# A change to a kernel

A Trainium2 kernel in Tile for eight cores. Each change is traced through the code before it is run; then its result is given, and at the end why.

## The inputs

From the reference program:

~~~python
D_MODEL = 2048
BATCH = 1
SEQ = 256
DEPTH = 1
GRID_W = 64
CTX_LEN = 256
RET_HEADS = 8
RET_DK = 128
RET_DV = 128
RET_CHUNK = 128
RET_W = RET_HEADS * RET_DV
MLA_HEADS = 8
MLA_Q_LORA = 512
MLA_KV_LORA = 256
MLA_NOPE = 128
MLA_ROPE = 64
MLA_DV = 128
MLA_W = MLA_HEADS * MLA_DV
Q_BLOCK = 128
MIX_W = RET_W + MLA_W
IN_SIZES = (RET_HEADS * RET_DK, RET_HEADS * RET_DK, RET_W, RET_W, MLA_Q_LORA, MLA_KV_LORA, MLA_ROPE)
IN_W = sum(IN_SIZES)
N_GROUPS = 4
EXPERTS_PER_GROUP = 8
TOP_K = 2
D_EXPERT = 512
ROPE_BASE = 10000.0
EPS = 1e-6
DEEPNORM_ALPHA = (2.0 * DEPTH) ** 0.25
DEEPNORM_BETA = (8.0 * DEPTH) ** -0.25
F32 = jnp.float32
kernel_name = 'hybrid_retention_mla_hmoe_diffusion_block'
~~~

## The kernel

This version passes the check below. Parts that the changes do not touch are left out, as marked.

~~~python
import numpy as np
from concourse import mybir
from contextlib import ExitStack
import concourse.bass as bass
from concourse.kernels.custom_comms.mesh import (
    tile_mesh_allgather_device as allgather, tile_mesh_alltoall_device as alltoall)
G = [list(range(8))]
ALL = ("core_a", "core_b", "hbm")
BF, F16, F32 = mybir.dt.bfloat16, mybir.dt.float16, mybir.dt.float32
AF = mybir.ActivationFunctionType
OP = mybir.AluOpType
EPS = 1e-6
ALPHA = 2.0 ** 0.25
D = 2048
C = 64
RING = 20
def input_shard_spec():
    ex = (None, ("core_a", "core_b"), "hbm", None, None)
    return {
        "expert_w_gate": ex, "expert_w_up": ex, "expert_w_down": ex,
        "w_uq": (None, None, ALL), "w_ukv": (None, None, ALL),
        "ret_decay": (None, None, ALL), "ret_gn_w": (None, ALL),
    }
def rope_tables():
    pos = np.arange(256)
    rows, cols = pos // 64, pos % 64
    def table(width):
        half = width // 2
        fr = 10000.0 ** (-np.arange(0, half, 2, dtype=np.float32) / half)
        cs, sn = [], []
        for p in (rows, cols):
            a = p[:, None].astype(np.float32) * fr[None].astype(np.float32)
            cs += [np.cos(a)]
            sn += [np.sin(a)]
        return np.concatenate(cs, 1), np.concatenate(sn, 1)
# ... lines 36 to 39 left out
def kernel(tc, ins, outs):
    nc = tc.nc
    V, A, P, T, S = nc.vector, nc.scalar, nc.gpsimd, nc.tensor, nc.sync
    out = outs[0]
    pid = S.partition_id()
# ... lines 45 to 61 left out
    with ExitStack() as top:
        sb = top.enter_context(tc.sbuf_pool(name="sb", bufs=1))
# ... lines 64 to 67 left out
        pa = pha.enter_context(tc.sbuf_pool(name="pa", bufs=1))
        p1 = phb.enter_context(tc.sbuf_pool(name="p1", bufs=1, side=right))
        def ps(dt=F32):
            return psp.tile([128, 512 if dt == F32 else 1024], dt, name="ps", tag="ps")
        bulk = []
        def load(o, i, ahead=3):
            ins_ = S.dma_start(out=o, in_=i)
            if len(bulk) >= ahead:
                tc.add_manual_dep(ins_.ins, bulk[-ahead].ins.name, mybir.DependencyInfo(
                    mybir.DependencyClass.Sync, mybir.DependencyReason.DATA), reason="pace")
            bulk.append(ins_)
            return ins_
        def load_ada(pool, part):
            ts = []
            for hf in range(2):
                t = pool.tile([128, 8, 256], BF, name="ada", tag="ada%d%d" % (part, hf) if pool is pa else "ew")
                src = ins["w_ada"][0, :, bass.ds(pid * 256 + 2048 * part, 256)].rearrange("(p k) c -> p k c", p=128)
                load(t[:], src[:, 8 * hf:8 * hf + 8, :])
                ts.append(t)
            return ts
        xc = pa.tile([64, 2048], BF, name="xc")
        for i, nm in enumerate(("x", "ctx")):
            for th in range(2):
                (S if i == 0 else A).dma_start(out=xc[32 * i + 16 * th:32 * i + 16 * th + 16, :],
                            in_=ins[nm][0, bass.ds((pid if i == 0 else pida) * 16 + 128 * th, 16), :])
        cc = sb.tile([128, 2, 16], BF, name="cc")
        k16 = sb.tile([128, 448], F16, name="k16")
        S.dma_start(out=k16[:], in_=c_f16[:, :])
        A.dma_start(out=cc[:, 0, :], in_=ins["c"].rearrange("o (p k) -> p (o k)", p=128))
        A.dma_start(out=cc[:, 1, :], in_=ins["c_ctx"].rearrange("(p k) -> p k", p=128))
        ropec = p1.tile([128, 2, 192], F32, name="ropec")
        A.dma_start(out=ropec[:], in_=c_rope[:, :, :])
        sel = sb.tile([32, 15, 128], F16, name="csel")
        A.dma_start(out=sel[:], in_=c_sel[:, :, :])
        brow = sb.tile([6, 256], BF, name="brow")
        S.dma_start(out=brow[:], in_=ins["b_ada"][0].rearrange("(j c) -> j c", j=6)[:, bass.ds(pid * 256, 256)])
        id16, tri16, blk16, iota16 = k16[:, 0:128], k16[:, 128:256], k16[:, 256:384], k16[:, 384:448]
        ada01 = [load_ada(pa, 0), load_ada(pa, 1)]
        wlx = pa.tile([128, 16, 104], BF, name="wlx")
        load(wlx[:], ins["w_in"][0, :, bass.ds(pid * 104 + 4096, 104)].rearrange("(k p) c -> p k c", p=128))
        wlc = pa.tile([128, 16, 40], BF, name="wlc")
        load(wlc[:], ins["w_in"][0, :, bass.ds(pid * 40 + 4608, 40)].rearrange("(k p) c -> p k c", p=128))
        wuq = p1.tile([128, 4, 192], BF, name="wuq")
        load(wuq[:], ins["w_uq"][0].rearrange("(p k) c -> p k c", p=128))
        wukv = p1.tile([128, 2, 256], BF, name="wukv")
        load(wukv[:], ins["w_ukv"][0].rearrange("(p k) c -> p k c", p=128))
        win = pa.tile([128, 16, 512], BF, name="win")
        for hf in range(2):
            for j in (0, 1, 2, 3):
                load(win[:, 8 * hf:8 * hf + 8, 128 * j:128 * j + 128],
                     ins["w_in"][0, 1024 * hf:1024 * hf + 1024, bass.ds(pid * 128 + 1024 * j, 128)].rearrange(
                         "(k p) c -> p k c", p=128))
        mhalf = sb.tile([128, 8], F32, name="mhalf")
        P.memset(mhalf[:], -0.5)
        dec = p1.tile([128, 2], BF, name="dec")
        P.dma_start(out=dec[:], in_=ins["ret_decay"].rearrange("a b c -> a (b c)").broadcast_to([128, 2]))
        nrm = p1.tile([128, 6], BF, name="nrm")
        P.dma_start(out=nrm[:, 0:4], in_=ins["mla_q_norm"][0].rearrange("(p k) -> p k", p=128))
        P.dma_start(out=nrm[:, 4:6], in_=ins["mla_kv_norm"][0].rearrange("(p k) -> p k", p=128))
        gnw = p1.tile([128, 128], BF, name="gnw")
        S.dma_start(out=gnw[:], in_=ins["ret_gn_w"].broadcast_to([128, 128]))
        lrow = sb.tile([4, 4, 512], BF, name="lrow")
        for i, nm in enumerate(("ln1_w", "ln1_b", "ln2_w", "ln2_b")):
            S.dma_start(out=lrow[:, i, :], in_=ins[nm][0].rearrange("(q c) -> q c", q=4))
        rb = sb.tile([32, 36], BF, name="rb")
        S.dma_start(out=rb[:, 0:4], in_=ins["router_group_b"][0:1, :].broadcast_to([32, 4]))
        S.dma_start(out=rb[:, 4:36], in_=ins["router_expert_b"].rearrange("o g e -> o (g e)").broadcast_to([32, 32]))
        one16 = sb.tile([128, 128], F16, name="one16")
        P.memset(one16[:], 1.0)
        dmat = p1.tile([128, 512], F32, name="dmat")
        P.iota(dmat[:].rearrange("p (a b) -> p a b", a=2), pattern=[[-128, 2], [1, 256]], base=0, channel_multiplier=-1,
               allow_small_or_imprecise_dtypes=True)
        rope = p1.tile([128, 2, 384], F32, name="rope")
        for th in range(2):
            for half, c0, o0 in ((32, 0, 0), (16, 128, 256)):
                n = 2 * half
                cv = ropec[:, th, c0:c0 + n].rearrange("p (h f) -> p h f", h=2)
                sv = ropec[:, th, c0 + n:c0 + 2 * n].rearrange("p (h f) -> p h f", h=2)
                cd = rope[:, th, o0:o0 + 2 * n].rearrange("p (h a f) -> p h a f", h=2, a=2)
                sd = rope[:, th, o0 + 2 * n:o0 + 4 * n].rearrange("p (h a f) -> p h a f", h=2, a=2)
                for a in range(2):
                    P.tensor_copy(cd[:, :, a, :], cv)
                P.tensor_scalar(out=sd[:, :, 0, :], in0=sv, scalar1=-1.0, scalar2=None, op0=OP.mult)
                P.tensor_copy(sd[:, :, 1, :], sv)
        id32 = sb.tile([128, 128], F32, name="id32")
        blk32 = sb.tile([128, 128], F32, name="blk32")
        V.tensor_copy(id32[:], id16)
        V.tensor_copy(blk32[:], blk16)
        def rstd(o, var_eps, n):
            P.tensor_tensor(out=o, in0=var_eps, in1=mhalf[:o.shape[0], 0:n], op=OP.pow)
        sc = pa.tile([128, 2, 16], F32, name="sc")
        sth = pa.tile([128, 2, 16], F32, name="sth")
        sh = sb.tile([128, 16, 2, 2], F16, name="sh")
        A.activation(out=sth[:], in_=cc[:], func=AF.Tanh, scale=0.5)
        st6 = pa.tile([64, 4, 6], F32, name="st6")
        for j in range(4):
            V.bn_stats(out=st6[:, j, :], in_=xc[:, 512 * j:512 * j + 512])
        mv = pa.tile([64, 4], F32, name="mv")
        V.bn_aggr(out=mv[:, 0:2], in_=st6[:])
        V.tensor_scalar(out=mv[:, 1:2], in0=mv[:, 1:2], scalar1=EPS, scalar2=None, op0=OP.add)
        rstd(mv[:, 2:3], mv[:, 1:2], 1)
        xn = pa.tile([64, 2048], F16, name="xn")
        xto = pa.tile([128, 16, 64], F16, name="xto")
        pt = ps(F16)
        for hf in range(2):
            hs = slice(1024 * hf, 1024 * hf + 1024)
# ... lines 174 to 178 left out
            if hf:
                V.tensor_copy(o_, pt[:, 512:1024])
            else:
                A.copy(out=o_, in_=pt[:, 0:512])
        xtg = pa.tile([128, 8, 16, 64], F16, name="xtg")
        V.scalar_tensor_tensor(out=sc[:], in0=sth[:], scalar=1.0, in1=cc[:], op0=OP.add, op1=OP.mult)
        V.tensor_scalar(out=sc[:], in0=sc[:], scalar1=0.5, scalar2=None, op0=OP.mult)
        V.tensor_copy(sh[:, :, 0, :].rearrange("p k s -> p s k"), sc[:])
        V.tensor_tensor(out=sh[:, :, 1, :].rearrange("p k s -> p s k"), in0=sc[:],
                        in1=sh[:, :, 0, :].rearrange("p k s -> p s k"), op=OP.subtract)
        pb_ = ps()
        for h in range(2):
            T.matmul(out=pb_[:, 6 * h:6 * h + 6], lhsT=brow[:, 128 * h:128 * h + 128], rhs=id16[:6, :6], start=True, stop=True)
        bcol = sb.tile([128, 6, 2], F32, name="bcol")
        V.tensor_copy(bcol[:].rearrange("p j h -> p h j"), pb_[:, 0:12].rearrange("p (h j) -> p h j", h=2))
        def ada_mm(dst, ts, h, n):
            for k in range(16):
                T.matmul(out=dst, lhsT=ts[k // 8][:, k % 8, 128 * h:128 * h + 128],
                         rhs=sh[:, k, :, 0:n], start=k == 0, stop=k == 15)
        mo = pa.tile([128, 2, 2, 2], F32, name="mo")
# ... lines 199 to 202 left out
        pmv = pm[:, 0:16].rearrange("p (j h l s) -> p j s h l", j=2, h=2, l=2)
        for j in range(2):
            if j:
                V.tensor_scalar(out=bcol[:, 1], in0=bcol[:, 1], scalar1=1.0, scalar2=None, op0=OP.add)
            V.tensor_tensor(out=mo[:, j], in0=pmv[:, j, :, :, 0], in1=bcol[:, j].unsqueeze(1).broadcast_to([128, 2, 2]), op=OP.add)
            V.tensor_tensor(out=mo[:, j], in0=mo[:, j], in1=pmv[:, j, :, :, 1], op=OP.add)
        modg = pa.tile([128, 8, 2, 2, 2], F32, name="modg")
        with tc.collective(replica_groups=G, shared_outs=[xtg[:], modg[:]], sems=2, stream="x") as cc_:
            i1 = cc_.remote_dma_broadcast_einops(xtg[:].rearrange("p r k t -> p r (k t)"), xto[:].rearrange("p k t -> p (k t)"),
                                                 remote_sem=cc_.sems[0], repeat="R p f -> S p R f")
            i2 = cc_.remote_dma_broadcast_einops(modg[:].rearrange("p r a b c -> p r (a b c)"),
                                                 mo[:].rearrange("p a b c -> p (a b c)"),
                                                 remote_sem=cc_.sems[1], repeat="R p f -> S p R f")
            cc_.wait_inc(cc_.sems[0], i1, acquire=[xtg[:]])
            cc_.wait_inc(cc_.sems[1], i2, acquire=[modg[:]])
        px = ps()
        for q in range(4):
            T.matmul(out=px[:], lhsT=sel[:, q], rhs=xc[0:32, 512 * q:512 * q + 512], start=q == 0, stop=q == 3)
        xa = sb.tile([128, 512], F32, name="xa")
        A.activation(out=xa[:], in_=px[:], func=AF.Copy, scale=ALPHA)
        KS = 128.0 ** -0.5
        lg = p1.tile([128, 6], F32, name="lg")
        V.scalar_tensor_tensor(out=lg[:, 0:2], in0=dec[:], scalar=-1.0, in1=dec[:], op0=OP.mult, op1=OP.min)
        A.activation(out=lg[:, 2:4], in_=lg[:, 0:2], func=AF.Exp)
        A.activation(out=lg[:, 2:4], in_=lg[:, 2:4], func=AF.Ln, bias=1.0)
        V.tensor_scalar(out=lg[:, 0:2], in0=dec[:], scalar1=0.0, scalar2=None, op0=OP.min)
        V.tensor_tensor(out=lg[:, 0:2], in0=lg[:, 0:2], in1=lg[:, 2:4], op=OP.subtract)
        nlg = p1.tile([128, 4], F32, name="nlg")
        V.tensor_scalar(out=nlg[:, 0:1], in0=lg[:, 1:2], scalar1=-1.0, scalar2=None, op0=OP.mult)
        V.tensor_scalar(out=nlg[:, 2:4], in0=lg[:, 0:2], scalar1=256.0, scalar2=None, op0=OP.mult)
        dk = p1.tile([128, 4, 256], F32, name="dk")
        dtmp = p1.tile([128, 512], F32, name="dtmp")
        dkc, dkx = dk[:, 0:2].rearrange("p a b -> p (a b)"), dk[:, 2:4].rearrange("p a b -> p (a b)")
        A.activation(out=dkc, in_=dmat[:], func=AF.Exp, scale=lg[:, 0:1], bias=nlg[:, 2:3])
        A.activation(out=dtmp[:], in_=dmat[:], func=AF.Exp, scale=nlg[:, 0:1], bias=nlg[:, 3:4])
        V.tensor_tensor(out=dkc, in0=dkc, in1=dtmp[:], op=OP.add)
        V.tensor_scalar(out=dkc, in0=dkc, scalar1=KS, scalar2=None, op0=OP.mult)
        for sgn in (0, 1):
            dd = p1.tile([128, 512], F32, name="dd", tag="dd")
            dm = p1.tile([128, 512], F32, name="dm", tag="dm")
            V.tensor_scalar(out=dd[:], in0=dmat[:], scalar1=0.0, scalar2=None, op0=OP.max if sgn == 0 else OP.min)
            A.activation(out=dd[:], in_=dd[:], func=AF.Exp, scale=lg[:, 0:1] if sgn == 0 else nlg[:, 0:1])
            V.tensor_scalar(out=dm[:], in0=dmat[:], scalar1=0.0, scalar2=KS, op0=OP.is_ge if sgn == 0 else OP.is_le, op1=OP.mult)
            V.tensor_tensor(out=dkx if sgn == 0 else dtmp[:], in0=dd[:], in1=dm[:], op=OP.mult)
        V.tensor_tensor(out=dkx, in0=dkx, in1=dtmp[:], op=OP.add)
        wuqf = p1.tile([128, 4, 192], F32, name="wuqf")
        wukvf = p1.tile([128, 2, 256], F32, name="wukvf")
        nrmf = p1.tile([128, 6], F32, name="nrmf")
        V.tensor_copy(nrmf[:], nrm[:])
        for k in range(4):
            V.tensor_scalar(out=wuqf[:, k], in0=wuq[:, k], scalar1=nrmf[:, k:k + 1], scalar2=None, op0=OP.mult)
        for k in range(2):
            V.tensor_scalar(out=wukvf[:, k], in0=wukv[:, k], scalar1=nrmf[:, 4 + k:5 + k], scalar2=None, op0=OP.mult)
        wv16 = p1.tile([128, 2, 128], F16, name="wv16")
        V.tensor_copy(wv16[:], wukvf[:, :, 128:256])
        xm = pa.tile([128, 16, 2, 256], F16, name="xm")
# ... lines 259 to 268 left out
                    (V if e_ == "V" else P).tensor_scalar(out=o_, in0=i_, scalar1=scl, scalar2=shf, op0=OP.mult, op1=OP.add)
        lat = pa.tile([128, 288], F32, name="lat")
# ... lines 271 to 276 left out
        for th in range(2):
            V.tensor_copy(lat[:, 104 * th:104 * th + 104], pl[th][:, 0:104])
            A.copy(out=lat[:, 208 + 40 * th:248 + 40 * th], in_=pl[2 + th][:, 0:40])
        lx = p1.tile([128, 2, 832], F32, name="lx", tag="lx")
        lc = p1.tile([128, 2, 320], F32, name="lc")
        cnk = p1.tile([128, 2048], F32, name="cnk", tag="t8a")
        cn = cnk[:, 0:1024].rearrange("p (a b) -> p a b", a=2)
        kn = cnk[:, 1024:2048].rearrange("p (a b) -> p a b", a=4)
        ckt = p1.tile([128, 2048], F32, name="ckt", tag="t8b")
        cnt = ckt[:, 0:1024].rearrange("p (a b) -> p a b", a=4)
        knt = ckt[:, 1024:2048].rearrange("p (a b) -> p a b", a=2)
        knt16 = p1.tile([128, 2, 512], F16, name="knt16")
        qp = p1.tile([128, 2, 64], F32, name="qp")
        kp = p1.tile([128, 2, 64], F32, name="kp")
        with tc.collective(replica_groups=G, shared_outs=[lx[:], lc[:]], sems=2, stream="l") as cc_:
            i1 = cc_.remote_dma_broadcast_einops(lx[:].rearrange("p h (r c) -> p h r c", r=8), lat[:, 0:208],
                                                 remote_sem=cc_.sems[0], repeat="R p (h c) -> S p h R c", sizes={"h": 2})
            i2 = cc_.remote_dma_broadcast_einops(lc[:].rearrange("p h (r c) -> p h r c", r=8), lat[:, 208:288],
                                                 remote_sem=cc_.sems[1], repeat="R p (h c) -> S p h R c", sizes={"h": 2})
            cc_.wait_inc(cc_.sems[0], i1, acquire=[lx[:]])
            cc_.wait_inc(cc_.sems[1], i2, acquire=[lc[:]])
        def do_rope(dst, src, th, n, nh, c0, s0):
            w = 4 * nh
            ct = rope[:, th, c0:c0 + w].unsqueeze(1).broadcast_to([128, n, w])
            t1 = p1.tile([128, 256], F32, name="rp1")
            t2 = p1.tile([128, 256], F32, name="rp2")
# ... lines 303 to 311 left out
        qkvg = [ps(), ps()]
        kvc = [ps(), ps()]
        for hf in range(2):
# ... lines 315 to 322 left out
        pha.close()
        ring = phr.enter_context(tc.sbuf_pool(name="ring", bufs=RING, reuse_waits="tile"))
        def wtile(shape):
            return ring.tile(shape, BF, name="ew", tag="ew")
        ada25 = [load_ada(ring, j) for j in (2, 3, 4, 5)]
        wo = p1.tile([128, 2, 2048], BF, name="wo")
        for j in range(2):
            load(wo[:, j, :], ins["w_o"][0, bass.ds(pid * 128 + 1024 * j, 128), :])
        rwg = sb.tile([128, 4, 4, 4], BF, name="rwg")
        rwe = sb.tile([128, 4, 4, 4, 8], BF, name="rwe")
# ... lines 333 to 335 left out
        ss = p1.tile([128, 6], F32, name="ss")
        junk = p1.tile([128, 512], F32, name="junk", tag="dm")
        junk2 = p1.tile([128, 512], F32, name="junk2", tag="dd")
# ... lines 339 to 346 left out
        V.tensor_scalar(out=ss[:, 0:2], in0=ss[:, 0:2], scalar1=1.0 / 512, scalar2=EPS, op0=OP.mult, op1=OP.add)
        rs = p1.tile([128, 6], F32, name="rs")
        rstd(rs[:, 0:2], ss[:, 0:2], 2)
        for th in range(2):
            do_rope(kp[:, th:th + 1], lx[:, th, 768:832].unsqueeze(1), th, 1, 16, 256, 320)
        V.tensor_scalar(out=ss[:, 2:6], in0=ss[:, 2:6], scalar1=1.0 / 256, scalar2=EPS, op0=OP.mult, op1=OP.add)
# ... lines 353 to 359 left out
        qk = p1.tile([128, 2, 2, 128], F16, name="qk")
        kc = p1.tile([128, 2, 128], F16, name="kc")
        vv = p1.tile([128, 4, 128], F16, name="vv")
        sg = p1.tile([128, 2, 128], F32, name="sg")
        tg = p1.tile([128, 2, 128], F32, name="tg")
        for th in range(2):
# ... lines 366 to 369 left out
        for th in range(2):
# ... lines 371 to 386 left out
        qpt = p1.tile([64, 256], F32, name="qpt")
        kpt = p1.tile([64, 512], F32, name="kpt")
        for th in range(2):
            T.transpose(out=ppk[:64, 128 * th:128 * th + 128], in_=lc[:, th, 256:320], identity=id32[:])
            T.transpose(out=ppk[:64, 256 + 128 * th:384 + 128 * th], in_=kp[:, th], identity=id32[:])
        A.copy(out=kpt[:], in_=ppk[:64])
        pqp = ps()
        for th in range(2):
# ... lines 395 to 397 left out
        for th in range(2):
            do_rope(qp[:, th:th + 1], pqp[:, 64 * th:64 * th + 64].unsqueeze(1), th, 1, 16, 256, 320)
        qn = p1.tile([128, 256], F32, name="qn")
# ... lines 401 to 404 left out
        kno = p1.tile([128, 512], F32, name="kno")
# ... lines 406 to 408 left out
        A.copy(out=kno[:], in_=pkn[:])
        for th in range(2):
# ... lines 411 to 414 left out
        for th in range(2):
# ... lines 416 to 418 left out
        for th in range(2):
# ... lines 420 to 422 left out
        qkt = p1.tile([128, 768], F16, name="qkt")
        A.copy(out=qkt[:], in_=pq[:, 0:768])
        pp = p1.tile([128, 2, 512], F16, name="pp")
        SCL = 192.0 ** -0.5
        psc = [ps(), ps()]
        mxs, pes = [], []
        for th in range(2):
            T.matmul(out=psc[th][:], lhsT=qn[:, 128 * th:128 * th + 128], rhs=kno[:], start=True, stop=False)
            T.matmul(out=psc[th][:], lhsT=qpt[:, 128 * th:128 * th + 128], rhs=kpt[:], start=False, stop=True)
            mx = p1.tile([128, 8], F32, name="mx", tag="mx%d" % th)
            V.tensor_reduce(out=mx[:, 0:1], in_=psc[th][:], axis=mybir.AxisListType.X, op=OP.max)
            V.tensor_scalar(out=mx[:, 1:2], in0=mx[:, 0:1], scalar1=-SCL, scalar2=None, op0=OP.mult)
            pe_ = p1.tile([128, 512], F32, name="pe_", tag="dd" if th else "dm")
# ... lines 436 to 438 left out
        at = p1.tile([128, 4, 256], F16, name="at")
# ... lines 440 to 447 left out
        vm = p1.tile([128, 4, 128], F16, name="vm")
# ... lines 449 to 453 left out
        A.copy(out=vm[:].rearrange("p a b -> p (a b)"), in_=pv[:])
        for th in range(2):
# ... lines 456 to 458 left out
        for th in range(2):
# ... lines 460 to 463 left out
        pt_s = p1.tile([128, 4, 256], F16, name="pt_s")
        for th in range(2):
# ... lines 466 to 468 left out
        A.copy(out=pt_s[:].rearrange("p a b -> p (a b)"), in_=ppt[:])
        ret = p1.tile([128, 2, 128], F16, name="ret")
        m2 = p1.tile([128, 2, 4], F32, name="m2")
        on = p1.tile([128, 2, 128], F32, name="on")
        for th in range(2):
            s6 = p1.tile([128, 6], F32, name="s6", tag="s6%d" % th)
            V.bn_stats(out=s6[:], in_=po[:, 128 * th:128 * th + 128])
            V.bn_aggr(out=m2[:, th, 0:2], in_=s6[:])
        V.tensor_scalar(out=m2[:, :, 2], in0=m2[:, :, 1], scalar1=EPS, scalar2=None, op0=OP.add)
        rstd(m2[:, :, 3], m2[:, :, 2], 2)
        for th in range(2):
            V.scalar_tensor_tensor(out=on[:, th], in0=po[:, 128 * th:128 * th + 128], scalar=m2[:, th, 0:1], in1=sg[:, th],
                                   op0=OP.subtract, op1=OP.mult)
        for th in range(2):
            V.tensor_scalar(out=ret[:, th], in0=on[:, th], scalar1=m2[:, th, 3:4], scalar2=None, op0=OP.mult)
        mixT = p1.tile([128, 2, 256], F16, name="mixT")
# ... lines 485 to 487 left out
        A.copy(out=mixT[:, 1], in_=pat[:, 0:256])
        pr = ps(F16)
        for th in range(2):
            T.transpose(out=pr[:, 128 * th:128 * th + 128], in_=ret[:, th], identity=id16)
        V.tensor_copy(mixT[:, 0], pr[:, 0:256])
        def mod_cols(j, ts):
            p_ = ps()
            for h in range(2):
                ada_mm(p_[:, 2 * h:2 * h + 2].unsqueeze(2), ts, h, 1)
            c_ = sb.tile([128, 2], F32, name="mc%d" % j)
            pv_ = p_[:, 0:4].rearrange("p (h l) -> p h l", h=2)
            V.tensor_tensor(out=c_[:], in0=pv_[:, :, 0], in1=bcol[:, j], op=OP.add)
            if j == 4:
                V.scalar_tensor_tensor(out=c_[:], in0=c_[:], scalar=1.0, in1=pv_[:, :, 1], op0=OP.add, op1=OP.add)
            else:
                V.tensor_tensor(out=c_[:], in0=c_[:], in1=pv_[:, :, 1], op=OP.add)
            return c_
        mcols = [mod_cols(j + 2, ada25[j]) for j in range(4)]
        mrow = p1.tile([1, 1024], F32, name="mrow")
# ... lines 507 to 513 left out
        mrg = sb.tile([8, 4, 256], F32, name="mrg")
        allgather(tc, mrg[:].rearrange("r j c -> r (j c)"), mrow[:], "R p f -> S (R p) f", replica_groups=G, stream="mr")
        sel8 = sb.tile([8, 10, 128], F32, name="sel8")
        V.tensor_copy(sel8[:], sel[0:8, 5:15])
        def spread(j, name):
            p_ = ps()
            for b in range(2):
                T.matmul(out=p_[:, 256 * b:256 * b + 256], lhsT=sel8[:, b], rhs=mrg[:, j], start=True, stop=True)
            t = sb.tile([128, 512], F32, name=name)
            A.copy(out=t[:], in_=p_[:])
            return t[:]
        lnw = []
        for i in range(4):
            pw_ = ps()
            T.matmul(out=pw_[:], lhsT=sel[0:4, 4], rhs=lrow[:, i], start=True, stop=True)
            t = sb.tile([128, 512], BF, name="lnw%d" % i)
            A.copy(out=t[:], in_=pw_[:])
            lnw.append(t)
        part = p1.tile([128, 4, 2, 512], F16, name="part", tag="t8a")
# ... lines 533 to 542 left out
        recv = p1.tile([128, 8, 512], F16, name="recv", tag="t8b")
# ... lines 544 to 566 left out
        rwf = p2.tile([128, 4, 4, 36], F32, name="rwf")
# ... lines 568 to 570 left out
        ida = p2.tile([128, 128], F32, name="ida")
        V.tensor_scalar(out=ida[:], in0=id32[:], scalar1=ALPHA, scalar2=None, op0=OP.mult)
        def norm_stats(u):
            s6 = p2.tile([128, 6], F32, name="ls6", tag="ls6")
            m = p2.tile([128, 8], F32, name="lm", tag="lm")
# ... lines 576 to 585 left out
        def affine_norm(dst, u, w, b):
            mu, rs_ = norm_stats(u)
            tmp = p2.tile([128, 512], F32, name="tmp", tag="tmp")
            V.scalar_tensor_tensor(out=tmp[:], in0=u, scalar=mu, in1=w, op0=OP.subtract, op1=OP.mult)
            V.scalar_tensor_tensor(out=dst, in0=tmp[:], scalar=rs_, in1=b, op0=OP.mult, op1=OP.add)
        u = p2.tile([128, 512], F32, name="u")
        h = p2.tile([128, 512], F32, name="h")
        V.tensor_tensor(out=u[:], in0=mix[:], in1=gate1, op=OP.mult)
        V.tensor_tensor(out=u[:], in0=u[:], in1=xa[:], op=OP.add)
        affine_norm(h[:], u[:], lnw[0][:], lnw[1][:])
        t32 = p2.tile([128, 512], F32, name="t32")
        t16 = p2.tile([128, 512], F16, name="t16")
        affine_norm(t32[:], h[:], scale2, shift2)
        V.tensor_copy(t16[:], t32[:])
        tg_ = p2.tile([128, 4, 2, 512], F16, name="tgath", tag="q8a")
# ... lines 601 to 605 left out
        ttT = p2.tile([128, 4, 128], F32, name="ttT")
        A.copy(out=ttT[:].rearrange("p j q -> p (j q)"), in_=ptt[:])
# ... lines 608 to 612 left out
        lgt = p2.tile([32, 36], F32, name="lgt")
        V.tensor_tensor(out=lgt[:], in0=plg[:32, 0:36], in1=rb[:], op=OP.add)
        rt = p2.tile([32, 64], F32, name="rt")
        V.tensor_reduce(out=rt[:, 0:1], in_=lgt[:, 0:4], axis=mybir.AxisListType.X, op=OP.max)
        V.tensor_scalar(out=rt[:, 4:8], in0=lgt[:, 0:4], scalar1=rt[:, 0:1], scalar2=None, op0=OP.subtract)
        A.activation(out=rt[:, 8:12], in_=rt[:, 4:8], func=AF.Exp, accum_out=rt[:, 1:2])
        oh = p2.tile([32, 8], F32, name="oh")
        V.tensor_scalar(out=oh[:, 0:4], in0=lgt[:, 0:4], scalar1=rt[:, 0:1], scalar2=None, op0=OP.is_equal)
# ... lines 621 to 623 left out
        V.tensor_tensor(out=oh[:, 1:4], in0=oh[:, 5:8], in1=oh[:, 4:7], op=OP.subtract)
        el = p2.tile([32, 8], F32, name="el")
        V.tensor_scalar(out=el[:], in0=lgt[:, 4:12], scalar1=oh[:, 0:1], scalar2=None, op0=OP.mult)
# ... lines 627 to 629 left out
        V.max(out=rt[:, 16:24], in_=el[:])
        V.tensor_scalar(out=rt[:, 24:32], in0=el[:], scalar1=rt[:, 16:17], scalar2=None, op0=OP.subtract)
        A.activation(out=rt[:, 32:40], in_=rt[:, 24:32], func=AF.Exp)
        V.tensor_scalar(out=rt[:, 40:48], in0=el[:], scalar1=rt[:, 17:18], scalar2=None, op0=OP.is_ge)
        V.tensor_tensor(out=rt[:, 32:40], in0=rt[:, 32:40], in1=rt[:, 40:48], op=OP.mult)
        V.tensor_reduce(out=rt[:, 2:3], in_=rt[:, 32:40], axis=mybir.AxisListType.X, op=OP.add)
        V.tensor_tensor(out=rt[:, 2:3], in0=rt[:, 2:3], in1=rt[:, 1:2], op=OP.mult)
        V.reciprocal(out=rt[:, 3:4], in_=rt[:, 2:3])
        V.tensor_scalar(out=rt[:, 32:40], in0=rt[:, 32:40], scalar1=rt[:, 3:4], scalar2=None, op0=OP.mult)
        gt = p2.tile([32, 32], F32, name="gt")
        for g in range(4):
            V.tensor_scalar(out=gt[:, 8 * g:8 * g + 8], in0=rt[:, 32:40], scalar1=oh[:, g:g + 1], scalar2=None, op0=OP.mult)
        gx = p2.tile([128, 2, 4], F32, name="gx")
        alltoall(tc, gx[:], gt[:], "R (th tl) (S e) -> S (R tl) th e", sizes={"th": 2, "e": 4}, replica_groups=G, stream="gx")
        mk = p2.tile([128, 8], F16, name="mk")
        gxv = gx[:].rearrange("p a b -> p (a b)")
        V.tensor_scalar(out=mk[:], in0=gxv, scalar1=0.0, scalar2=None, op0=OP.is_gt)
# ... lines 647 to 649 left out
        pos = p2.tile([128, 8], F32, name="pos")
        V.tensor_scalar(out=pos[:], in0=mk[:], scalar1=-1024.0, scalar2=1024.0, op0=OP.mult, op1=OP.add)
        V.tensor_tensor(out=pos[:], in0=pos[:], in1=ppos[:, 0:8], op=OP.add)
        selt = p2.tile([128, 8, 64], F16, name="sel")
        selg = p2.tile([128, 8, 64], F16, name="selg")
        V.tensor_tensor(out=selt[:], in0=iota16.unsqueeze(1).broadcast_to([128, 8, 64]),
                        in1=pos[:].unsqueeze(2).broadcast_to([128, 8, 64]), op=OP.is_equal)
        V.tensor_tensor(out=selg[:], in0=selt[:], in1=gxv.unsqueeze(2).broadcast_to([128, 8, 64]), op=OP.mult)
        tsel = p2.tile([128, 16, 256], F16, name="tsel")
# ... lines 659 to 671 left out
        sgt = p2.tile([128, 2, 2, 128], F16, name="sgt")
# ... lines 673 to 677 left out
        g2b = p2.tile([128, 4, 512], F32, name="g2b")
# ... lines 679 to 683 left out
        ysel = p2.tile([128, 2, 2048], F16, name="ysel")
        ypart = p2.tile([128, 2, 4, 512], F16, name="ypart")
        recv2 = p2.tile([128, 8, 512], F16, name="recv2")
        def down(e, n, hid):
            py = ps()
            o64 = slice(64 * (e % 2), 64 * (e % 2) + 64)
            for ft in range(4):
                rhs = chunks[e, 2, n][:, ft, :] if e == 3 else chunks[e, 2, ft][:, 512 * n:512 * n + 512]
                T.matmul(out=py[o64, :], lhsT=hid[:, ft, :], rhs=rhs, start=ft == 0, stop=ft == 3)
            A.copy(out=ysel[o64, e // 2, 512 * n:512 * n + 512], in_=py[o64, :])
        for e in range(4):
# ... lines 695 to 701 left out
            th_ = p2.tile([128, 256], F32, name="th_", tag="th_")
            A.activation(out=th_[:], in_=pgu[:, 0:256], func=AF.Tanh, scale=0.5)
            V.scalar_tensor_tensor(out=th_[:], in0=th_[:], scalar=1.0, in1=pgu[:, 0:256], op0=OP.add, op1=OP.mult)
            hid = p2.tile([128, 4, 64], F16, name="hid", tag="hid%d" % (e % 2))
# ... lines 706 to 728 left out
        ob = p2.tile([128, 512], BF, name="ob")
        affine_norm(ob[:], acc[:], lnw[2][:], lnw[3][:])
        og = p2.tile([128, 4, 2, 512], BF, name="og")
        allgather(tc, og[:].rearrange("p q h c -> p (q h) c"), ob[:], "R (a tl) c -> S (R tl) a c",
                  sizes={"tl": 16}, replica_groups=G, stream="og")
        for th in range(2):
# ... lines 735 to 738 left out
~~~

## The check

Each version is built for the chip and then run in the instruction-level simulator with its race detector on. The run must end, and the outputs must be finite and agree with the reference within bounds. A version can fail by a data race, a semaphore race, a deadlock, NaN or inf, wrong values, a read of memory that it has not written, or a refusal by the build. The simulator fills memory that was never written with NaN and refuses most reads of bytes that still belong to an earlier tile. Tile gives a tile its slot at its first write; tiles of one tag take their slots in the order in which the code first writes them, while other ready work may be reordered; a deadlock over slots is found when the kernel is built. The race detector takes semaphore waits and drains, with what follows from them, as order. Queue order serves between TensorE's matmuls and transposes, except in the row-tile case below; on another engine it does not order a compute instruction's write after an earlier compute instruction's read, whatever the distance. It also counts as data races, when nothing orders them, two engines on one PSUM bank and 32-partition quadrant, reads included; two matmuls from different row tiles of one tiling mode into one bank and quadrant; and two Pool instructions in which different Q7 cores both read or both write the same 16 partitions, the cores being counted from each operand's start partition. A wait on an engine's compute instruction covers its earlier compute instructions. Most reads of SBUF or PSUM bytes last written under another tensor's name are refused, padding included.

## Change 1, to the kernel above

~~~diff
--- before.py
+++ after.py
@@ -70,22 +70,26 @@
         def ps(dt=F32):
             return psp.tile([128, 512 if dt == F32 else 1024], dt, name="ps", tag="ps")
         bulk = []
-        def load(o, i, ahead=3):
+        def load(o, i, ahead=3, after=None):
             ins_ = S.dma_start(out=o, in_=i)
             if len(bulk) >= ahead:
                 tc.add_manual_dep(ins_.ins, bulk[-ahead].ins.name, mybir.DependencyInfo(
                     mybir.DependencyClass.Sync, mybir.DependencyReason.DATA), reason="pace")
+            if after is not None:
+                tc.add_manual_dep(ins_.ins, after.ins.name, mybir.DependencyInfo(
+                    mybir.DependencyClass.Sync, mybir.DependencyReason.DATA), reason="behind the exchange")
             bulk.append(ins_)
             return ins_
         def load_ada(pool, part):
             ts = []
             for hf in range(2):
-                t = pool.tile([128, 8, 256], BF, name="ada", tag="ada%d%d" % (part, hf) if pool is pa else "ew")
+                t = (pool.tile([128, 8, 256], BF, name="ada%d%d" % (part, hf), offset=4096 * (1 + 2 * part + hf)) if pool is pa
+                     else pool.tile([128, 8, 256], BF, name="ada", tag="ew"))
                 src = ins["w_ada"][0, :, bass.ds(pid * 256 + 2048 * part, 256)].rearrange("(p k) c -> p k c", p=128)
                 load(t[:], src[:, 8 * hf:8 * hf + 8, :])
                 ts.append(t)
             return ts
-        xc = pa.tile([64, 2048], BF, name="xc")
+        xc = pa.tile([64, 2048], BF, name="xc", offset=0)
         for i, nm in enumerate(("x", "ctx")):
             for th in range(2):
                 (S if i == 0 else A).dma_start(out=xc[32 * i + 16 * th:32 * i + 16 * th + 16, :],
@@ -103,20 +107,6 @@
         S.dma_start(out=brow[:], in_=ins["b_ada"][0].rearrange("(j c) -> j c", j=6)[:, bass.ds(pid * 256, 256)])
         id16, tri16, blk16, iota16 = k16[:, 0:128], k16[:, 128:256], k16[:, 256:384], k16[:, 384:448]
         ada01 = [load_ada(pa, 0), load_ada(pa, 1)]
-        wlx = pa.tile([128, 16, 104], BF, name="wlx")
-        load(wlx[:], ins["w_in"][0, :, bass.ds(pid * 104 + 4096, 104)].rearrange("(k p) c -> p k c", p=128))
-        wlc = pa.tile([128, 16, 40], BF, name="wlc")
-        load(wlc[:], ins["w_in"][0, :, bass.ds(pid * 40 + 4608, 40)].rearrange("(k p) c -> p k c", p=128))
-        wuq = p1.tile([128, 4, 192], BF, name="wuq")
-        load(wuq[:], ins["w_uq"][0].rearrange("(p k) c -> p k c", p=128))
-        wukv = p1.tile([128, 2, 256], BF, name="wukv")
-        load(wukv[:], ins["w_ukv"][0].rearrange("(p k) c -> p k c", p=128))
-        win = pa.tile([128, 16, 512], BF, name="win")
-        for hf in range(2):
-            for j in (0, 1, 2, 3):
-                load(win[:, 8 * hf:8 * hf + 8, 128 * j:128 * j + 128],
-                     ins["w_in"][0, 1024 * hf:1024 * hf + 1024, bass.ds(pid * 128 + 1024 * j, 128)].rearrange(
-                         "(k p) c -> p k c", p=128))
         mhalf = sb.tile([128, 8], F32, name="mhalf")
         P.memset(mhalf[:], -0.5)
         dec = p1.tile([128, 2], BF, name="dec")
@@ -124,50 +114,39 @@
         nrm = p1.tile([128, 6], BF, name="nrm")
         P.dma_start(out=nrm[:, 0:4], in_=ins["mla_q_norm"][0].rearrange("(p k) -> p k", p=128))
         P.dma_start(out=nrm[:, 4:6], in_=ins["mla_kv_norm"][0].rearrange("(p k) -> p k", p=128))
-        gnw = p1.tile([128, 128], BF, name="gnw")
-        S.dma_start(out=gnw[:], in_=ins["ret_gn_w"].broadcast_to([128, 128]))
-        lrow = sb.tile([4, 4, 512], BF, name="lrow")
-        for i, nm in enumerate(("ln1_w", "ln1_b", "ln2_w", "ln2_b")):
-            S.dma_start(out=lrow[:, i, :], in_=ins[nm][0].rearrange("(q c) -> q c", q=4))
-        rb = sb.tile([32, 36], BF, name="rb")
-        S.dma_start(out=rb[:, 0:4], in_=ins["router_group_b"][0:1, :].broadcast_to([32, 4]))
-        S.dma_start(out=rb[:, 4:36], in_=ins["router_expert_b"].rearrange("o g e -> o (g e)").broadcast_to([32, 32]))
         one16 = sb.tile([128, 128], F16, name="one16")
         P.memset(one16[:], 1.0)
         dmat = p1.tile([128, 512], F32, name="dmat")
         P.iota(dmat[:].rearrange("p (a b) -> p a b", a=2), pattern=[[-128, 2], [1, 256]], base=0, channel_multiplier=-1,
                allow_small_or_imprecise_dtypes=True)
-        rope = p1.tile([128, 2, 384], F32, name="rope")
-        for th in range(2):
-            for half, c0, o0 in ((32, 0, 0), (16, 128, 256)):
-                n = 2 * half
-                cv = ropec[:, th, c0:c0 + n].rearrange("p (h f) -> p h f", h=2)
-                sv = ropec[:, th, c0 + n:c0 + 2 * n].rearrange("p (h f) -> p h f", h=2)
-                cd = rope[:, th, o0:o0 + 2 * n].rearrange("p (h a f) -> p h a f", h=2, a=2)
-                sd = rope[:, th, o0 + 2 * n:o0 + 4 * n].rearrange("p (h a f) -> p h a f", h=2, a=2)
-                for a in range(2):
-                    P.tensor_copy(cd[:, :, a, :], cv)
-                P.tensor_scalar(out=sd[:, :, 0, :], in0=sv, scalar1=-1.0, scalar2=None, op0=OP.mult)
-                P.tensor_copy(sd[:, :, 1, :], sv)
-        id32 = sb.tile([128, 128], F32, name="id32")
-        blk32 = sb.tile([128, 128], F32, name="blk32")
-        V.tensor_copy(id32[:], id16)
-        V.tensor_copy(blk32[:], blk16)
         def rstd(o, var_eps, n):
             P.tensor_tensor(out=o, in0=var_eps, in1=mhalf[:o.shape[0], 0:n], op=OP.pow)
-        sc = pa.tile([128, 2, 16], F32, name="sc")
-        sth = pa.tile([128, 2, 16], F32, name="sth")
+        KS = 128.0 ** -0.5
+        dd, dm = [], []
+        for sgn in (0, 1):
+            a_ = p1.tile([128, 512], F32, name="dd%d" % sgn)
+            b_ = p1.tile([128, 512], F32, name="dm%d" % sgn)
+            V.tensor_scalar(out=a_[:], in0=dmat[:], scalar1=0.0, scalar2=None, op0=OP.max if sgn == 0 else OP.min)
+            V.tensor_scalar(out=b_[:], in0=dmat[:], scalar1=0.0, scalar2=KS, op0=OP.is_ge if sgn == 0 else OP.is_le, op1=OP.mult)
+            dd.append(a_)
+            dm.append(b_)
+        lg = p1.tile([128, 6], F32, name="lg")
+        V.scalar_tensor_tensor(out=lg[:, 0:2], in0=dec[:], scalar=-1.0, in1=dec[:], op0=OP.mult, op1=OP.min)
+        A.activation(out=lg[:, 2:4], in_=lg[:, 0:2], func=AF.Exp)
+        A.activation(out=lg[:, 2:4], in_=lg[:, 2:4], func=AF.Ln, bias=1.0)
+        sc = pa.tile([128, 2, 16], F32, name="sc", offset=26784)
+        sth = pa.tile([128, 2, 16], F32, name="sth", offset=26912)
         sh = sb.tile([128, 16, 2, 2], F16, name="sh")
         A.activation(out=sth[:], in_=cc[:], func=AF.Tanh, scale=0.5)
-        st6 = pa.tile([64, 4, 6], F32, name="st6")
+        st6 = pa.tile([64, 4, 6], F32, name="st6", offset=26624)
         for j in range(4):
             V.bn_stats(out=st6[:, j, :], in_=xc[:, 512 * j:512 * j + 512])
-        mv = pa.tile([64, 4], F32, name="mv")
+        mv = pa.tile([64, 4], F32, name="mv", offset=26752)
         V.bn_aggr(out=mv[:, 0:2], in_=st6[:])
         V.tensor_scalar(out=mv[:, 1:2], in0=mv[:, 1:2], scalar1=EPS, scalar2=None, op0=OP.add)
         rstd(mv[:, 2:3], mv[:, 1:2], 1)
-        xn = pa.tile([64, 2048], F16, name="xn")
-        xto = pa.tile([128, 16, 64], F16, name="xto")
+        xn = pa.tile([64, 2048], F16, name="xn", offset=20480)
+        xto = pa.tile([128, 16, 64], F16, name="xto", offset=24576)
         pt = ps(F16)
         for hf in range(2):
             hs = slice(1024 * hf, 1024 * hf + 1024)
@@ -177,25 +156,49 @@
                 T.transpose(out=pt[:, 64 * k:64 * k + 64], in_=xn[:, 128 * k:128 * k + 128], identity=id16[:64, :64])
             o_ = xto[:, 8 * hf:8 * hf + 8].rearrange("p k t -> p (k t)")
             if hf:
-                V.tensor_copy(o_, pt[:, 512:1024])
+                pin = V.tensor_copy(o_, pt[:, 512:1024])
             else:
                 A.copy(out=o_, in_=pt[:, 0:512])
-        xtg = pa.tile([128, 8, 16, 64], F16, name="xtg")
+        xtg = pa.tile([128, 8, 16, 64], F16, name="xtg", offset=28672)
         V.scalar_tensor_tensor(out=sc[:], in0=sth[:], scalar=1.0, in1=cc[:], op0=OP.add, op1=OP.mult)
         V.tensor_scalar(out=sc[:], in0=sc[:], scalar1=0.5, scalar2=None, op0=OP.mult)
         V.tensor_copy(sh[:, :, 0, :].rearrange("p k s -> p s k"), sc[:])
         V.tensor_tensor(out=sh[:, :, 1, :].rearrange("p k s -> p s k"), in0=sc[:],
                         in1=sh[:, :, 0, :].rearrange("p k s -> p s k"), op=OP.subtract)
+        V.tensor_scalar(out=lg[:, 0:2], in0=dec[:], scalar1=0.0, scalar2=None, op0=OP.min)
+        V.tensor_tensor(out=lg[:, 0:2], in0=lg[:, 0:2], in1=lg[:, 2:4], op=OP.subtract)
+        nlg = p1.tile([128, 4], F32, name="nlg")
+        V.tensor_scalar(out=nlg[:, 0:1], in0=lg[:, 1:2], scalar1=-1.0, scalar2=None, op0=OP.mult)
+        V.tensor_scalar(out=nlg[:, 2:4], in0=lg[:, 0:2], scalar1=256.0, scalar2=None, op0=OP.mult)
+        dk = p1.tile([128, 4, 256], F32, name="dk")
+        dkc, dkx = dk[:, 0:2].rearrange("p a b -> p (a b)"), dk[:, 2:4].rearrange("p a b -> p (a b)")
+        A.activation(out=dd[0][:], in_=dd[0][:], func=AF.Exp, scale=lg[:, 0:1])
+        A.activation(out=dd[1][:], in_=dd[1][:], func=AF.Exp, scale=nlg[:, 0:1])
+        dtmp = p1.tile([128, 512], F32, name="dtmp")
+        A.activation(out=dkc, in_=dmat[:], func=AF.Exp, scale=lg[:, 0:1], bias=nlg[:, 2:3])
+        A.activation(out=dtmp[:], in_=dmat[:], func=AF.Exp, scale=nlg[:, 0:1], bias=nlg[:, 3:4])
+        id32 = sb.tile([128, 128], F32, name="id32")
+        blk32 = sb.tile([128, 128], F32, name="blk32")
+        V.tensor_copy(id32[:], id16)
+        V.tensor_copy(blk32[:], blk16)
         pb_ = ps()
         for h in range(2):
             T.matmul(out=pb_[:, 6 * h:6 * h + 6], lhsT=brow[:, 128 * h:128 * h + 128], rhs=id16[:6, :6], start=True, stop=True)
         bcol = sb.tile([128, 6, 2], F32, name="bcol")
         V.tensor_copy(bcol[:].rearrange("p j h -> p h j"), pb_[:, 0:12].rearrange("p (h j) -> p h j", h=2))
+        wlx = pa.tile([128, 16, 104], BF, name="wlx", offset=45056)
+        load(wlx[:], after=pin, i=ins["w_in"][0, :, bass.ds(pid * 104 + 4096, 104)].rearrange("(k p) c -> p k c", p=128))
+        wlc = pa.tile([128, 16, 40], BF, name="wlc", offset=48384)
+        load(wlc[:], ins["w_in"][0, :, bass.ds(pid * 40 + 4608, 40)].rearrange("(k p) c -> p k c", p=128))
+        wuq = p1.tile([128, 4, 192], BF, name="wuq")
+        load(wuq[:], ins["w_uq"][0].rearrange("(p k) c -> p k c", p=128))
+        wukv = p1.tile([128, 2, 256], BF, name="wukv")
+        load(wukv[:], ins["w_ukv"][0].rearrange("(p k) c -> p k c", p=128))
         def ada_mm(dst, ts, h, n):
             for k in range(16):
                 T.matmul(out=dst, lhsT=ts[k // 8][:, k % 8, 128 * h:128 * h + 128],
                          rhs=sh[:, k, :, 0:n], start=k == 0, stop=k == 15)
-        mo = pa.tile([128, 2, 2, 2], F32, name="mo")
+        mo = pa.tile([128, 2, 2, 2], F32, name="mo", offset=27040)
         pm = ps()
         for j in range(2):
             for h in range(2):
@@ -205,8 +208,8 @@
             if j:
                 V.tensor_scalar(out=bcol[:, 1], in0=bcol[:, 1], scalar1=1.0, scalar2=None, op0=OP.add)
             V.tensor_tensor(out=mo[:, j], in0=pmv[:, j, :, :, 0], in1=bcol[:, j].unsqueeze(1).broadcast_to([128, 2, 2]), op=OP.add)
-            V.tensor_tensor(out=mo[:, j], in0=mo[:, j], in1=pmv[:, j, :, :, 1], op=OP.add)
-        modg = pa.tile([128, 8, 2, 2, 2], F32, name="modg")
+            mo_in = V.tensor_tensor(out=mo[:, j], in0=mo[:, j], in1=pmv[:, j, :, :, 1], op=OP.add)
+        modg = pa.tile([128, 8, 2, 2, 2], F32, name="modg", offset=50944)
         with tc.collective(replica_groups=G, shared_outs=[xtg[:], modg[:]], sems=2, stream="x") as cc_:
             i1 = cc_.remote_dma_broadcast_einops(xtg[:].rearrange("p r k t -> p r (k t)"), xto[:].rearrange("p k t -> p (k t)"),
                                                  remote_sem=cc_.sems[0], repeat="R p f -> S p R f")
@@ -220,42 +223,21 @@
             T.matmul(out=px[:], lhsT=sel[:, q], rhs=xc[0:32, 512 * q:512 * q + 512], start=q == 0, stop=q == 3)
         xa = sb.tile([128, 512], F32, name="xa")
         A.activation(out=xa[:], in_=px[:], func=AF.Copy, scale=ALPHA)
-        KS = 128.0 ** -0.5
-        lg = p1.tile([128, 6], F32, name="lg")
-        V.scalar_tensor_tensor(out=lg[:, 0:2], in0=dec[:], scalar=-1.0, in1=dec[:], op0=OP.mult, op1=OP.min)
-        A.activation(out=lg[:, 2:4], in_=lg[:, 0:2], func=AF.Exp)
-        A.activation(out=lg[:, 2:4], in_=lg[:, 2:4], func=AF.Ln, bias=1.0)
-        V.tensor_scalar(out=lg[:, 0:2], in0=dec[:], scalar1=0.0, scalar2=None, op0=OP.min)
-        V.tensor_tensor(out=lg[:, 0:2], in0=lg[:, 0:2], in1=lg[:, 2:4], op=OP.subtract)
-        nlg = p1.tile([128, 4], F32, name="nlg")
-        V.tensor_scalar(out=nlg[:, 0:1], in0=lg[:, 1:2], scalar1=-1.0, scalar2=None, op0=OP.mult)
-        V.tensor_scalar(out=nlg[:, 2:4], in0=lg[:, 0:2], scalar1=256.0, scalar2=None, op0=OP.mult)
-        dk = p1.tile([128, 4, 256], F32, name="dk")
-        dtmp = p1.tile([128, 512], F32, name="dtmp")
-        dkc, dkx = dk[:, 0:2].rearrange("p a b -> p (a b)"), dk[:, 2:4].rearrange("p a b -> p (a b)")
-        A.activation(out=dkc, in_=dmat[:], func=AF.Exp, scale=lg[:, 0:1], bias=nlg[:, 2:3])
-        A.activation(out=dtmp[:], in_=dmat[:], func=AF.Exp, scale=nlg[:, 0:1], bias=nlg[:, 3:4])
-        V.tensor_tensor(out=dkc, in0=dkc, in1=dtmp[:], op=OP.add)
-        V.tensor_scalar(out=dkc, in0=dkc, scalar1=KS, scalar2=None, op0=OP.mult)
-        for sgn in (0, 1):
-            dd = p1.tile([128, 512], F32, name="dd", tag="dd")
-            dm = p1.tile([128, 512], F32, name="dm", tag="dm")
-            V.tensor_scalar(out=dd[:], in0=dmat[:], scalar1=0.0, scalar2=None, op0=OP.max if sgn == 0 else OP.min)
-            A.activation(out=dd[:], in_=dd[:], func=AF.Exp, scale=lg[:, 0:1] if sgn == 0 else nlg[:, 0:1])
-            V.tensor_scalar(out=dm[:], in0=dmat[:], scalar1=0.0, scalar2=KS, op0=OP.is_ge if sgn == 0 else OP.is_le, op1=OP.mult)
-            V.tensor_tensor(out=dkx if sgn == 0 else dtmp[:], in0=dd[:], in1=dm[:], op=OP.mult)
-        V.tensor_tensor(out=dkx, in0=dkx, in1=dtmp[:], op=OP.add)
-        wuqf = p1.tile([128, 4, 192], F32, name="wuqf")
-        wukvf = p1.tile([128, 2, 256], F32, name="wukvf")
-        nrmf = p1.tile([128, 6], F32, name="nrmf")
-        V.tensor_copy(nrmf[:], nrm[:])
-        for k in range(4):
-            V.tensor_scalar(out=wuqf[:, k], in0=wuq[:, k], scalar1=nrmf[:, k:k + 1], scalar2=None, op0=OP.mult)
-        for k in range(2):
-            V.tensor_scalar(out=wukvf[:, k], in0=wukv[:, k], scalar1=nrmf[:, 4 + k:5 + k], scalar2=None, op0=OP.mult)
-        wv16 = p1.tile([128, 2, 128], F16, name="wv16")
-        V.tensor_copy(wv16[:], wukvf[:, :, 128:256])
-        xm = pa.tile([128, 16, 2, 256], F16, name="xm")
+        win = pa.tile([128, 16, 512], BF, name="win", offset=53248)
+        for hf in range(2):
+            for j in (0, 1, 2, 3):
+                load(after=mo_in, o=win[:, 8 * hf:8 * hf + 8, 128 * j:128 * j + 128],
+                     i=ins["w_in"][0, 1024 * hf:1024 * hf + 1024, bass.ds(pid * 128 + 1024 * j, 128)].rearrange(
+                         "(k p) c -> p k c", p=128))
+        gnw = p1.tile([128, 128], BF, name="gnw")
+        S.dma_start(out=gnw[:], in_=ins["ret_gn_w"].broadcast_to([128, 128]))
+        lrow = sb.tile([4, 4, 512], BF, name="lrow")
+        for i, nm in enumerate(("ln1_w", "ln1_b", "ln2_w", "ln2_b")):
+            S.dma_start(out=lrow[:, i, :], in_=ins[nm][0].rearrange("(q c) -> q c", q=4))
+        rb = sb.tile([32, 36], BF, name="rb")
+        S.dma_start(out=rb[:, 0:4], in_=ins["router_group_b"][0:1, :].broadcast_to([32, 4]))
+        S.dma_start(out=rb[:, 4:36], in_=ins["router_expert_b"].rearrange("o g e -> o (g e)").broadcast_to([32, 32]))
+        xm = pa.tile([128, 16, 2, 256], F16, name="xm", offset=69632)
         eng = "VAVVAVPVVAVVAVPVVAVVAVPVVAVVAVPV"
         for k in range(16):
             for s in range(2):
@@ -267,7 +249,19 @@
                     A.activation(out=o_, in_=i_, func=AF.Identity, bias=shf, scale=scl)
                 else:
                     (V if e_ == "V" else P).tensor_scalar(out=o_, in0=i_, scalar1=scl, scalar2=shf, op0=OP.mult, op1=OP.add)
-        lat = pa.tile([128, 288], F32, name="lat")
+        rope = p1.tile([128, 2, 384], F32, name="rope")
+        for th in range(2):
+            for half, c0, o0 in ((32, 0, 0), (16, 128, 256)):
+                n = 2 * half
+                cv = ropec[:, th, c0:c0 + n].rearrange("p (h f) -> p h f", h=2)
+                sv = ropec[:, th, c0 + n:c0 + 2 * n].rearrange("p (h f) -> p h f", h=2)
+                cd = rope[:, th, o0:o0 + 2 * n].rearrange("p (h a f) -> p h a f", h=2, a=2)
+                sd = rope[:, th, o0 + 2 * n:o0 + 4 * n].rearrange("p (h a f) -> p h a f", h=2, a=2)
+                for a in range(2):
+                    P.tensor_copy(cd[:, :, a, :], cv)
+                P.tensor_scalar(out=sd[:, :, 0, :], in0=sv, scalar1=-1.0, scalar2=None, op0=OP.mult)
+                P.tensor_copy(sd[:, :, 1, :], sv)
+        lat = pa.tile([128, 288], F32, name="lat", offset=49664)
         pl = [ps() for _ in range(4)]
         for k in range(16):
             for s, w, n in ((0, wlx, 104), (1, wlc, 40)):
@@ -309,6 +303,21 @@
                 for a in range(2):
                     V.tensor_tensor(out=t2v[:, :, a, :], in0=sv[:, :, 1 - a, :], in1=st[:, :, a, :], op=OP.mult)
             V.tensor_tensor(out=dst, in0=t1v, in1=t2[:, 0:n * w].rearrange("p (n w) -> p n w", n=n), op=OP.add)
+        V.tensor_tensor(out=dkx, in0=dd[0][:], in1=dm[0][:], op=OP.mult)
+        V.tensor_tensor(out=dd[1][:], in0=dd[1][:], in1=dm[1][:], op=OP.mult)
+        V.tensor_tensor(out=dkx, in0=dkx, in1=dd[1][:], op=OP.add)
+        V.tensor_tensor(out=dkc, in0=dkc, in1=dtmp[:], op=OP.add)
+        V.tensor_scalar(out=dkc, in0=dkc, scalar1=KS, scalar2=None, op0=OP.mult)
+        wuqf = p1.tile([128, 4, 192], F32, name="wuqf")
+        wukvf = p1.tile([128, 2, 256], F32, name="wukvf")
+        nrmf = p1.tile([128, 6], F32, name="nrmf")
+        V.tensor_copy(nrmf[:], nrm[:])
+        for k in range(4):
+            V.tensor_scalar(out=wuqf[:, k], in0=wuq[:, k], scalar1=nrmf[:, k:k + 1], scalar2=None, op0=OP.mult)
+        for k in range(2):
+            V.tensor_scalar(out=wukvf[:, k], in0=wukv[:, k], scalar1=nrmf[:, 4 + k:5 + k], scalar2=None, op0=OP.mult)
+        wv16 = p1.tile([128, 2, 128], F16, name="wv16")
+        V.tensor_copy(wv16[:], wukvf[:, :, 128:256])
         qkvg = [ps(), ps()]
         kvc = [ps(), ps()]
         for hf in range(2):
@@ -324,18 +333,19 @@
         ring = phr.enter_context(tc.sbuf_pool(name="ring", bufs=RING, reuse_waits="tile"))
         def wtile(shape):
             return ring.tile(shape, BF, name="ew", tag="ew")
-        ada25 = [load_ada(ring, j) for j in (2, 3, 4, 5)]
+        ada25 = [load_ada(ring, j) for j in (2, 3, 4)]
         wo = p1.tile([128, 2, 2048], BF, name="wo")
         for j in range(2):
             load(wo[:, j, :], ins["w_o"][0, bass.ds(pid * 128 + 1024 * j, 128), :])
+        ada25.append(load_ada(ring, 5))
         rwg = sb.tile([128, 4, 4, 4], BF, name="rwg")
         rwe = sb.tile([128, 4, 4, 4, 8], BF, name="rwe")
         load(rwg[:], ins["router_group_w"][0].rearrange("(q p j) g -> p q j g", q=4, p=128))
         for g in range(4):
             load(rwe[:, g], ins["router_expert_w"][0, g].rearrange("(q p j) e -> p q j e", q=4, p=128))
         ss = p1.tile([128, 6], F32, name="ss")
-        junk = p1.tile([128, 512], F32, name="junk", tag="dm")
-        junk2 = p1.tile([128, 512], F32, name="junk2", tag="dd")
+        junk = p1.tile([128, 512], F32, name="junk", tag="pe1")
+        junk2 = p1.tile([128, 512], F32, name="junk2", tag="pe0")
         srcs = [(lx[:, 0, 0:512], 512), (lx[:, 1, 0:512], 512), (lc[:, 0, 0:256], 256), (lc[:, 1, 0:256], 256),
                 (lx[:, 0, 512:768], 256), (lx[:, 1, 512:768], 256)]
         for i in (0, 1):
@@ -432,7 +442,7 @@
             mx = p1.tile([128, 8], F32, name="mx", tag="mx%d" % th)
             V.tensor_reduce(out=mx[:, 0:1], in_=psc[th][:], axis=mybir.AxisListType.X, op=OP.max)
             V.tensor_scalar(out=mx[:, 1:2], in0=mx[:, 0:1], scalar1=-SCL, scalar2=None, op0=OP.mult)
-            pe_ = p1.tile([128, 512], F32, name="pe_", tag="dd" if th else "dm")
+            pe_ = p1.tile([128, 512], F32, name="pe_", tag="pe%d" % th)
             A.activation(out=pe_[:], in_=psc[th][:], func=AF.Exp, scale=SCL, bias=mx[:, 1:2], accum_out=mx[:, 2:3])
             mxs.append(mx)
             pes.append(pe_)
~~~

### Trace

1. Hunks in order.
   - `load` gains `after`. The `ada` and `xc` tiles get fixed offsets in `pa`.
   - Loads of `wlx`, `wlc`, `wuq`, `wukv`, `win`, `gnw`, `lrow` and `rb` move later.
   - The `rope` and `id32`/`blk32` builds move. The decay work is split, with new `p1` tiles `dd0`, `dd1`, `dm0`, `dm1`.
   - `pin` and `mo_in` are captured. All other `pa` tiles get offsets.
   - The decay products and the scaling of `wuqf`/`wukvf` move behind `do_rope`.
   - The `ada25` load order changes around `wo`. `junk`, `junk2` and `pe_` move from tags `dm`/`dd` to `pe0`/`pe1`.

2. Do any `pa` offsets overlap? In bytes per partition:
   - `xc` 0-4096; `ada` at 4096·(1+2·part+hf), so 4096, 8192, 12288 and 16384, ending at 20480.
   - `xn` 20480-24576; `xto` 24576-26624; `st6` 26624-26720; `mv` 26752-26768; `sc` 26784-26912; `sth` 26912-27040; `mo` 27040-27072.
   - `xtg` 28672-45056; `wlx` 45056-48384; `wlc` 48384-49664; `lat` 49664-50816; `modg` 50944-51200.
   - `win` 53248-69632; `xm` 69632-86016.

   None overlap, and each start is a multiple of 32. The pool spans 86016 bytes. Its packed sum was 82208.

3. Can the new load edges close a cycle? The first trips put four `ada` loads in `bulk`. `wlx` is the fifth and waits for the second, `bulk[-3]`, and for `pin`. `pin` is `V.tensor_copy(o_, pt[:, 512:1024])`, fed by `xc`, `xn` and the transposes, none of which needs `wlx`. A middle trip, the first `win` load, waits for an older load (`wlc`) and for `mo_in`. `mo_in` needs `pm`, hence `sh` and the four `ada` tiles loaded earlier on S, and `bcol` from `brow`, also earlier. The last `win` trip has the same edge. `mo_in` holds the j=1 instruction when the loop ends. There is no cycle through these edges.

4. Is each moved producer ahead of its reader? `wlx`, `wlc` and `win` are loaded before the latent and projection matmuls. `rope` is written before any `do_rope` call. `id32` is built before the f32 transposes. `wuqf`, `wukvf` and `wv16` are written ahead of the projection phase. `gnw`, `lrow` and `rb` still precede their printed readers. `KS` is defined before `scalar2=KS`. Nothing unwritten is read in the printed lines.

5. Does the decay arithmetic stay the same? For sgn 0, `dd[0]` is max(d,0), then Exp with scale `lg[:, 0:1]`. For sgn 1, `dd[1]` is min(d,0), then Exp with `nlg[:, 0:1]`. `lg[:, 0:2]` first holds -|dec| for Exp/Ln and is rewritten later; that write after a read is tracked and ordered by Tile. `dkx` = `dd[0]`·`dm[0]`, plus `dd[1]`·`dm[1]`. `dtmp` is now used only for `dkc`. The sums are equal to the old ones.

6. Do the two loop trips of `a_` and `b_` share a slot? If the tag followed the Python variable, `a_` of sgn 1 would take the slot of `dd[0]`. The passing code builds `t = sb.tile(..., name="lnw%d" % i)` and keeps all four alive in a one-buffer pool, so distinct names give distinct slots. `dd0`, `dd1`, `dm0` and `dm1` are four slots.

7. Tags `pe0`/`pe1`: `junk` and `junk2` are statistics scratch, finished before the score phase. `pe_` for th=0 then takes `pe0` and for th=1 `pe1`. Reuse runs forward only, so no slot cycle forms. The `ada25` list is still indexed 0 to 3 with part 5 last, and only eight of the 20 ring slots are taken by it.

8. Space is therefore the remaining place. `p1` held two 2048-byte slots, `dd` and `dm`. It now holds six, `dd0`, `dd1`, `dm0`, `dm1`, `pe0` and `pe1`: growth of 8192. Printed `p1` tiles, padded to 32:
   - `ropec` 1536, `wuq` 1536, `wukv` 1024, `dec`+`nrm` 64, `gnw` 256, `dmat` 2048, `rope` 3072, `lg`+`nlg` 64, `dk` 4096, `dtmp` 2048, the dd/dm four 8192: 23936.
   - `wuqf` 3072, `wukvf` 2048, `nrmf` 32, `wv16` 512: 29600.
   - `lx` 6656, `lc` 2560, `t8a`+`t8b` 16384, `knt16` 2048, `qp`+`kp` 1024, `rp1`+`rp2` 2048, `wo` 8192, `ss`+`rs` 64, `pe0`+`pe1` 4096: 72672.
   - `qk` 1024, `kc` 512, `vv` 1024, `sg` 1024, `tg` 1024: 77280.
   - `qpt` 1024, `kpt` 2048, `qn` 1024, `kno` 2048, `qkt` 1536, `pp` 2048, `mx` 64: 87072.
   - `at` 2048, `vm` 1024, `pt_s` 2048, `ret` 512, `m2` 32, `on` 1024, `s6` 64, `mixT` 1024, `mrow` 4096: 98944.

9. Printed `sb` tiles: `cc` 64, `k16` 896, `sel` 3840, `brow` 512, `mhalf` 32, `lrow` 4096, `rb` 96, `one16` 256, `id32`+`blk32` 1024, `sh` 128, `bcol` 64, `xa` 2048, `rwg` 128, `rwe` 1024, `mc` 128, `mrg` 4096, `sel8` 5120, `lnw` 4096. That is 27648. `gate1`, `scale2` and `shift2` from `spread` add 6144: 33792.

10. The ring is RING·4096 = 81920, live together with `p1` and `sb`. Before the change: 90752 + 81920 + 33792 = 206464. After: 98944 + 81920 + 33792 = 214656. The Trainium skill's SBUF page gives 224 KiB active, less 16 KiB of DMA-descriptor scratch, about 208 KiB usable. The new total is 1664 over, before the hidden tiles. The old total leaves about 6,400. The kernel issues Pool DMAs, which use that scratch.

11. Does the earlier phase escape? If `p1` is reserved whole, `pa` at 86016 gives 98944 + 86016 + 33792 = 218752, which is worse. Releasing `pa` before the ring does not help, because the ring phase alone exceeds the limit.

12. Weighing: ordering, values and tags close through steps 2 to 7. The space total overruns on every schedule, as it is fixed when the pools are laid out. The doubt is whether the build really withholds the 16 KiB scratch here; with the full 229376 bytes both totals would fit, and then the riskiest access would be the `win` load gated on `mo_in`, closed by the `ada` loads standing ahead of it. The forecast is that the build refuses the kernel for lack of SBUF.

Verdict before the run: the build refuses it (chance of passing: 35 in 100).

### Result

The version was refused by the build.

~~~text
ValueError: Not enough space for pool "p1" with 96.625 kb per partition, max_allocated=0 in MemoryType.SB. There was 90.84375 kb per partition left
Pool allocated at kernel.py:69
~~~

## Trying a fix

Steps 8 and 11 found the fault: `p1` needs 96.625 kb, the 98944 bytes of step 8, against 90.84375 kb, or 93024, left. A repair must free 5920 bytes; sharing dead decay slots with `junk`, `junk2`, `pe_` and `kno` frees 6144 and keeps the new order.

~~~diff
--- before.py
+++ after.py
@@ -125,6 +125,6 @@
         dd, dm = [], []
         for sgn in (0, 1):
-            a_ = p1.tile([128, 512], F32, name="dd%d" % sgn)
-            b_ = p1.tile([128, 512], F32, name="dm%d" % sgn)
+            a_ = p1.tile([128, 512], F32, name="dd%d" % sgn, tag="dd%d" % sgn)
+            b_ = p1.tile([128, 512], F32, name="dm%d" % sgn, tag="dm%d" % sgn)
             V.tensor_scalar(out=a_[:], in0=dmat[:], scalar1=0.0, scalar2=None, op0=OP.max if sgn == 0 else OP.min)
             V.tensor_scalar(out=b_[:], in0=dmat[:], scalar1=0.0, scalar2=KS, op0=OP.is_ge if sgn == 0 else OP.is_le, op1=OP.mult)
@@ -345,6 +345,6 @@
             load(rwe[:, g], ins["router_expert_w"][0, g].rearrange("(q p j) e -> p q j e", q=4, p=128))
         ss = p1.tile([128, 6], F32, name="ss")
-        junk = p1.tile([128, 512], F32, name="junk", tag="pe1")
-        junk2 = p1.tile([128, 512], F32, name="junk2", tag="pe0")
+        junk = p1.tile([128, 512], F32, name="junk", tag="dm0")
+        junk2 = p1.tile([128, 512], F32, name="junk2", tag="dd0")
         srcs = [(lx[:, 0, 0:512], 512), (lx[:, 1, 0:512], 512), (lc[:, 0, 0:256], 256), (lc[:, 1, 0:256], 256),
                 (lx[:, 0, 512:768], 256), (lx[:, 1, 512:768], 256)]
@@ -413,5 +413,5 @@
             T.matmul(out=pqn[:, 0:256], lhsT=wuqf[:, k, 0:128], rhs=cnt[:, k], start=k == 0, stop=k == 3)
         V.tensor_copy(qn[:], pqn[:, 0:256])
-        kno = p1.tile([128, 512], F32, name="kno")
+        kno = p1.tile([128, 512], F32, name="kno", tag="dd1")
         pkn = ps()
         for k in range(2):
@@ -443,5 +443,5 @@
             V.tensor_reduce(out=mx[:, 0:1], in_=psc[th][:], axis=mybir.AxisListType.X, op=OP.max)
             V.tensor_scalar(out=mx[:, 1:2], in0=mx[:, 0:1], scalar1=-SCL, scalar2=None, op0=OP.mult)
-            pe_ = p1.tile([128, 512], F32, name="pe_", tag="pe%d" % th)
+            pe_ = p1.tile([128, 512], F32, name="pe_", tag="dm0" if th else "dd0")
             A.activation(out=pe_[:], in_=psc[th][:], func=AF.Exp, scale=SCL, bias=mx[:, 1:2], accum_out=mx[:, 2:3])
             mxs.append(mx)
~~~

Dropping `pe0`, `pe1` and the separate `kno` slot brings `p1` to 92800 bytes, 224 under what the message leaves. The main risk is a second fault, in the moved loads or fixed offsets, that the refused build never reached; it weighs more than the thin space margin. Chance of passing: 77 in 100.

The patched version passed the check.

The patched version passed, so 92800 bytes for `p1` fit, and no second fault showed; it was not run on a chip. The patch cures the fault: the bytes are really freed and the moved loads stay. In exchange, `kno` must follow the last use of `dd1`, and `junk` and `junk2` follow `dm0` and `dd0`. Dead slots `dm1` and `dtmp` could be shared likewise; the hunks were not tested singly.

## Why change 1 failed

The deciding rule is that, for tiles placed without an offset, a distinct tag or name in a one-buffer pool is its own slot for the pool's whole life, whether or not its tile is dead. It comes from the language and from the `lnw%d` tiles; the limit comes from the message. Before the change `junk`, `junk2` and `pe_` took the `dd` and `dm` slots after the decay work, which held `p1` at 90752 bytes.

On a chip. The build refuses this version, so no program exists and nothing reaches a chip.

The trace in hindsight. Step 8 decided it: its growth and its p1 total hold, and the message confirms the total to the byte. Steps 9 and 10 then found an overrun for the ring phase, 1664 bytes before hidden tiles, and step 11 a larger one with `pa`. The message puts the pool 5920 over what was left.

Step 9 rested on left-out lines for the calls of `spread`. Step 12's doubt, whether the scratch is withheld, is settled in effect: against 229376 bytes the totals of steps 10 and 11 would have fitted.

To carry over. When a change splits shared-tag tiles into separately named ones to hoist work, add up the pool in bytes, count the old tags that still live under new names, and compare with what the other pools leave.
